# A change to a kernel

A Trainium2 kernel in Tile. Each change is traced through the code before it is run; then its result is given, and at the end why.

## The inputs

From the reference program:

~~~python
D_MODEL = 2048
BATCH = 1
SEQ = 256
DEPTH = 1
RMS_EPS = 1e-6
RWKV_WIDTH = D_MODEL // 2
RWKV_HEAD = 64
RWKV_HEADS = RWKV_WIDTH // RWKV_HEAD
DECAY_RANK = 64
AAA_RANK = 64
GATE_RANK = 160
RWKV_GN_EPS = 64e-5
S5_WIDTH = D_MODEL // 2
S5_GROUP = 16
S5_GROUPS = S5_WIDTH // S5_GROUP
S5_STATE = 64
DT_MIN = 1e-3
DT_MAX = 1e-1
N_GROUPS = 4
EXPERTS_PER_GROUP = 8
N_EXPERTS = N_GROUPS * EXPERTS_PER_GROUP
TOP_K_INNER = 2
D_EXPERT = D_MODEL // 4
RWKV_SPLITS = [RWKV_WIDTH, 2 * RWKV_WIDTH, 3 * RWKV_WIDTH, 3 * RWKV_WIDTH + DECAY_RANK, 3 * RWKV_WIDTH + DECAY_RANK + AAA_RANK]
RWKV_COLS = 3 * RWKV_WIDTH + DECAY_RANK + AAA_RANK + GATE_RANK
IN_SPLITS = [RWKV_COLS, RWKV_COLS + S5_WIDTH, RWKV_COLS + S5_WIDTH + D_MODEL]
IN_COLS = RWKV_COLS + S5_WIDTH + 2 * D_MODEL
kernel_name = "hybrid_rwkv7_s5_hmoe_block"
~~~

The reference program's inputs, by name, type and shape:

~~~text
x: float32 [1, 256, 2048]
norm_mix_g: float32 [1, 2048]
w_in: float32 [1, 2048, 8480]
rwkv_mu: float32 [1, 3360]
rwkv_w0: float32 [1, 1024]
rwkv_w_up: float32 [1, 64, 1024]
rwkv_a0: float32 [1, 1024]
rwkv_a_up: float32 [1, 64, 1024]
rwkv_g_up: float32 [1, 160, 1024]
rwkv_k_k: float32 [1, 1024]
rwkv_k_a: float32 [1, 1024]
rwkv_r_k: float32 [1, 16, 64]
rwkv_ln_w: float32 [1, 1024]
rwkv_ln_b: float32 [1, 1024]
rwkv_w_out: float32 [1, 1024, 2048]
s5_lam_re: float32 [1, 64, 64]
s5_lam_im: float32 [1, 64, 64]
s5_log_step: float32 [1, 64]
s5_b_re: float32 [1, 64, 64, 16]
s5_b_im: float32 [1, 64, 64, 16]
s5_c_re: float32 [1, 64, 16, 64]
s5_c_im: float32 [1, 64, 16, 64]
s5_d: float32 [1, 1024]
s5_w_glu_v: float32 [1, 1024, 2048]
s5_w_glu_g: float32 [1, 1024, 2048]
w_out: float32 [1, 2048, 2048]
norm_ffn_g: float32 [1, 2048]
router_group_w: float32 [1, 2048, 4]
router_group_b: float32 [1, 4]
router_expert_w: float32 [1, 2048, 32]
router_expert_b: float32 [1, 32]
moe_w_gate: float32 [1, 32, 2048, 512]
moe_w_up: float32 [1, 32, 2048, 512]
moe_w_down: float32 [1, 32, 512, 2048]
norm_final_g: float32 [2048]
~~~

## The kernel

This version passes the check below. Parts that the changes do not touch are left out, as marked.

~~~python
import math
from contextlib import ExitStack
import concourse.bass as bass
import concourse.tile as tile
from concourse import mybir
from concourse.masks import make_identity
from concourse._compat import with_exitstack
F32 = mybir.dt.float32
F32R = mybir.dt.float32r
I32 = mybir.dt.int32
AF = mybir.ActivationFunctionType
OP = mybir.AluOpType
AX = mybir.AxisListType
PSUM = bass.MemoryType.PSUM
DRAM = bass.MemoryType.DRAM
T = 256
D = 2048
W = 1024
NE = 32
CAP = 32
RMS_EPS = 1e-6
GN_EPS = 64e-5
C0 = math.exp(-0.5)
MAGIC = 12582912.0
TWO_PI = 2.0 * math.pi
PC = {}
# ... lines 27 to 31 left out
NPC = _o
class Timeline:
    LAT = 0.12
    def __init__(self):
        self.clk = dict.fromkeys(("pe", "dve", "act", "pool", "dma"), 0.0)
        self.wr, self.rd, self.base, self.ring = {}, {}, {}, {}
        self.table = self.rec = None
    def place(self, tag, bufs, t):
        r = self.ring.setdefault(tag, [])
        r.append(t.tensor.name)
        if len(r) > bufs:
            old = r.pop(0)
            self.base[r[-1]] = max([0.0] + [e for d in (self.wr, self.rd) for e, _ in d.get(old, {}).values()])
        return t
    def _cells(self, ap):
        row, n = ap.ap[0]
        row = row or 1 << 30
        p, c = divmod(ap.offset, row)
        ext = sum(st * (k - 1) for st, k in ap.ap[1:])
        nm = ap.tensor.name
        if nm not in self.wr:
            self.wr[nm], self.rd[nm] = {}, {}
        return nm, [(q, x) for q in range(p // 32, (p + n - 1) // 32 + 1) for x in range(c // 32, (c + ext) // 32 + 1)]
    def late(self, aps, d):
        for ap in aps:
            nm, cells = self._cells(ap)
            w = self.wr[nm]
            w.update((x, (w[x][0] + d, "dma")) for x in cells)
    def stamp(self, ap, t):
        nm, cells = self._cells(ap)
        self.wr[nm].update(dict.fromkeys(cells, (t, "dma")))
    def data(self, op):
        eng, t = op.eng, 0.0
        for a in op.ins:
            nm, cells = self._cells(a)
            w = self.wr[nm]
            for x in cells:
                if x in w:
                    t = max(t, w[x][0] + (op.own if w[x][1] == eng else self.LAT))
        for a in op.outs:
            nm, cells = self._cells(a)
            t = max(t, self.base.get(nm, 0.0) + self.LAT)
            for d in (self.wr[nm], self.rd[nm]):
                for x in cells:
                    if x in d and d[x][1] != eng:
                        t = max(t, d[x][0] + self.LAT)
        return t
    def emit(self, op):
        if op.eng is None:
            return op.f()
        c = op.cost
        if op.fn not in (None, AF.Copy, AF.Identity, AF.Square, AF.Abs, self.table):
            self.table = op.fn
            c += 1.28
# ... lines 86 to 96 left out
    def do(self, op):
        if self.rec is None:
            return self.emit(op)
        self.rec.append(op)
class Op:
    def __init__(self, eng, f, cost=0.0, outs=(), ins=(), own=0.0, fn=None, dma=False):
        self.eng, self.f, self.cost, self.outs, self.ins, self.own, self.fn, self.dma = eng, f, cost, outs, ins, own, fn, dma
class Paced:
    def __init__(self, eng, kind, tl):
        self._e, self._k, self._tl = eng, kind, tl
    def __getattr__(self, name):
        f = getattr(self._e, name)
        def g(*a, **k):
            aps = [x for x in a if hasattr(x, "tensor")]
            outs = [k[n] for n in ("out", "accum_out") if k.get(n) is not None]
            if "out" not in k:
                outs.append(aps.pop(0))
            ins = aps + [x for n, x in k.items() if n not in ("out", "accum_out") and hasattr(x, "tensor")]
            n = 1
            for d in outs[-1].shape[1:]:
                n *= d
            own, fn = 0.0, None
            if self._k == "pe":
                if name == "transpose":
                    c = 0.85e-3 * n
                else:
                    r, w = k["rhs"], k["lhsT"]
                    c = 0.42e-3 * n if r.dtype == F32R else 1.68e-3 * max(n, 64)
                    if w.shape[1] <= 64:
                        c *= 0.5 if w.shape[1] == 64 else 0.3
            elif self._k == "act":
                own = 0.1
                c = 0.085 + n * 0.84e-3 + 0.08 * sum(hasattr(k.get(x), "tensor") for x in ("scale", "bias"))
                fn = next((x for x in list(a) + list(k.values()) if isinstance(x, AF)), None)
            elif name == "dma_start":
                c = 1.0
            else:
                fast = name in ("tensor_scalar", "tensor_copy", "memset")
                c = 0.07 + n * (0.52e-3 if fast else 6.3e-3 if name == "reciprocal" else 1.04e-3)
                own = 0.1
            return self._tl.do(Op(self._k, lambda: f(*a, **k), c, outs, ins, own, fn, name == "dma_start"))
        return g
class Stream:
    def __init__(self, gen, tl, prio=0.0):
        self.gen, self.tl, self.prio, self.q, self.live, self.t = gen, tl, prio, [], True, None
    def head(self):
        while True:
            while self.q and self.q[0].eng is None:
                self.q.pop(0).f()
            if self.q or not self.live:
                return self.q[0] if self.q else None
            self.tl.rec, self.t = self.q, None
            try:
                d = next(self.gen)
            except StopIteration:
                d, self.live = None, False
            self.tl.rec = None
            if isinstance(d, str) and not self.q:
                return None
    def run(self):
        n = 1
        while self.q[0].eng == "pe" and n < len(self.q) and self.q[n].eng == "pe":
            n += 1
        return n
    def start(self):
        if self.t is None:
            self.t = max(self.tl.data(o) for o in self.q[:self.run()])
        return max(self.t, self.tl.clk[self.q[0].eng])
    def go(self):
        for _ in range(self.run()):
            self.tl.emit(self.q.pop(0))
        self.t = None
_BLOCKS = (["u%d" % j for j in range(8)] + ["lora", "xg"] + [c + str(j) for c in "rkv" for j in range(8)] +
           ["ga%d" % j for j in range(16)] + ["gb%d" % j for j in range(16)])
@with_exitstack
def hybrid_block(ctx: ExitStack, tc: tile.TileContext, x, win, win32, par, lora, gup, sb, sc, wglu, wro, wout,
                 rw, rb, mgu, md, fing, out):
    nc = tc.nc
    ctx.enter_context(tc.manual_schedule())
    cp = ctx.enter_context(tc.tile_pool(name="cp", bufs=1))
    ar = ctx.enter_context(tc.tile_pool(name="ar", bufs=1))
    psA = ctx.enter_context(ExitStack())
    pm = psA.enter_context(tc.tile_pool(name="pm", bufs=1, space=PSUM))
    sf = psA.enter_context(tc.tile_pool(name="sf", bufs=1))
    sw = psA.enter_context(tc.tile_pool(name="sw", bufs=1))
    pools = [sf]
    dr = ctx.enter_context(tc.tile_pool(name="dr", bufs=1, space=DRAM))
    cnt = [0]
    NA, NB, NW, NX = 18, 3, 2, 4
    live = [0]
    tl = Timeline()
    clk = tl.clk
    act, dve, pe, pool = (Paced(e, n, tl) for e, n in ((nc.scalar, "act"), (nc.vector, "dve"), (nc.tensor, "pe"),
                                                       (nc.gpsimd, "pool")))
    def slot(name, dtype=F32):
        cnt[0] += 1
        live[0] += 1
        assert live[0] <= NA, name
        return ar.tile([128, 2048], dtype, tag="a", bufs=NA, name=f"{name}_{cnt[0]}")
    def half(name, dtype=F32):
        cnt[0] += 1
        return ar.tile([128, 1024], dtype, tag="b", bufs=NB + 1, name=f"{name}_{cnt[0]}")
    def ctl(f):
        tl.do(Op(None, f))
    def free(n=1):
        def f():
            live[0] -= n
        ctl(f)
    def room(n):
        return live[0] + n <= NA
    def stile(shape, tag, bufs=2, dtype=F32):
        cnt[0] += 1
        return pools[0].tile(shape, dtype, tag=tag, bufs=bufs, name=f"{tag}_{cnt[0]}")
    halves = []
    rkv = lambda hf: ["%s%d" % (c, 4 * hf + j) for c in "rkv" for j in range(4)]
    blocks = lambda c, n: ["%s%d" % (c, j) for j in range(n)]
    r0, r1, gb_ = rkv(0), rkv(1), blocks("gb", 16)
    ORDER = (["u0","u1","lora"]+r0[:4]+["u2"]+r0[4:8]+["u3"]+r0[8:]+["u4","xg","w32","u5"]+gb_[:5]+["u6"]+gb_[5:8]+["u7"]+r1+gb_[8:]+blocks("ga",16) + blocks("glu", 16) + blocks("ro", 8))
    for n in ORDER:
        if n == "w32":
            halves.append((win32, 512))
            continue
        w = wglu[int(n[3:])] if n[:3] == "glu" else wro[int(n[2:])] if n[:2] == "ro" else win[_BLOCKS.index(n)]
        halves += [(w[:, 0:1024], 1024), (w[:, 1024:2048], 1024)]
    for n in range(4):
        for kh in range(8):
            halves.append((wout[kh * 256:(kh + 1) * 256, n * 512:(n + 1) * 512].rearrange("(k p) c -> p k c", p=128), 1024))
    etiles = []
    for e in range(NE + 1):
        if e < NE:
            etiles += [mgu[e, t] for t in range(8)]
        if e:
            etiles += [md[e - 1, k * 128:(k + 1) * 128, :] for k in range(4)]
    class Experts:
        def __init__(self):
            self.n = self.pos = self.spare = self.more = 0
            self.t, self.used = {}, []
        def issue(self, upto=10 ** 6, spare=0):
            while self.n < min(upto, len(etiles)) and (self.more or room(1 + spare)):
                x_ = self.more > 0
                if x_:
                    self.more -= 1
                    t = pools[0].tile([128, 2048], F32, tag="wx", bufs=NX, name=f"wx{self.n}")
                else:
                    t = slot("wt")
                nc.sync.dma_start(t, etiles[self.n])
                self.t[self.n] = (t, x_)
                self.n += 1
        def next(self):
            self.issue(self.pos + 1)
            self.pos += 1
            t, x_ = self.t.pop(self.pos - 1)
            self.used.append(x_)
            return t
        def done(self):
            self.more += sum(self.used)
            free(len(self.used) - sum(self.used))
            self.used = []
            self.issue(spare=self.spare)
    xw = Experts()
    class Halves:
        def __init__(self):
            self.pos = self.nd = self.nh = self.ok = self.used = 0
            self.raw, self.hi, self.lo, self.free = {}, {}, {}, []
        def load(self, upto):
            while self.nd < min(upto, len(halves)):
                src, w = halves[self.nd]
                t = half("wr")
                d = t[:, :w] if len(src.shape) == 2 else t.rearrange("p (k c) -> p k c", k=2)
                nc.sync.dma_start(d, src)
                self.raw[self.nd] = t
                clk["dma"] = max(clk["dma"], self.free[self.nd - NB] if self.nd >= NB else 6.0) + 1.5
                tl.stamp(t, clk["dma"] + 2.0)
                self.nd += 1
        def make(self, n, tag):
            w = halves[n][1]
            t = tl.place(tag, NW + 1, sw.tile([128, 1024], F32R, tag=tag, bufs=NW + 1, name=f"{tag}{n}"))
            if w < 1024:
                pool.memset(t[:, w:w + 128].bitcast(F32), 0.0)
            return t, w
        def split(self, n):
# ... lines 278 to 280 left out
            act.copy(t[:, :w], raw[:, :w])
            self.hi[n] = t
            t, w = self.make(n, "wl")
            dve.tensor_tensor(t[:, :w], raw[:, :w], self.hi[n].bitcast(F32)[:, :w], op=OP.subtract)
            self.lo[n] = t
            self.nh += 1
            def f():
                self.free.append(clk["dve"])
                self.ok += 1
            ctl(f)
        def splits(self):
            while self.nh < len(halves):
                while self.nh > self.used + NW:
                    yield "wait"
                self.split(self.nh)
                yield
        def upto(self, n):
            while self.nh < min(n, len(halves)):
                self.split(self.nh)
        def next(self):
            self.pos += 1
            return self.hi.pop(self.pos - 1), self.lo.pop(self.pos - 1)
        def done(self):
            def f():
                self.used += 1
            ctl(f)
    def split(hi, lo, src):
        act.copy(hi, src)
        dve.tensor_tensor(lo, src, hi.bitcast(F32), op=OP.subtract)
    hv = Halves()
    def mm3(ps, w, a, start, stop):
        for i, (x_, y_) in enumerate(((0, 0), (0, 1), (1, 0))):
            pe.matmul(ps, lhsT=w[x_], rhs=a[y_], start=start and i == 0, stop=stop and i == 2)
    xt = [slot("x") for _ in range(2)]
    for i in range(2):
        for h in range(2):
            nc.sync.dma_start(xt[i][:, h * 1024:(h + 1) * 1024], x[i * 128:(i + 1) * 128, h * 1024:(h + 1) * 1024])
    hv.load(NB - 1)
    prm = cp.tile([128, NPC], F32, name="prm")
    nc.gpsimd.dma_start(prm, par)
    def P(n, j=0, w=1):
        return prm[:, PC[n] + j:PC[n] + j + w]
    ident = cp.tile([128, 128], F32, name="ident")
    make_identity(nc, ident)
    jp = half("jp")[:, :128]
    pool.iota(jp, pattern=[[1, 128]], base=0, channel_multiplier=-1, allow_small_or_imprecise_dtypes=True)
    iot = cp.tile([128, T], F32, name="iot")
    pool.iota(iot, pattern=[[1, T]], base=0, channel_multiplier=0, allow_small_or_imprecise_dtypes=True)
    mask = cp.tile([128, 2, 128], F32, name="mask")
    dve.tensor_scalar(mask[:, 0], jp, 0.0, None, op0=OP.is_gt)
    dve.tensor_scalar(mask[:, 1], jp, 0.0, None, op0=OP.is_ge)
    bones = sf.tile([128, 128], F32, name="bones")
# ... lines 333 to 335 left out
    hsel = sf.tile([128, 4, 8], F32, name="hsel")
# ... lines 337 to 340 left out
    hsel_t = sf.tile([8, 4, 128], F32, name="hsel_t")
    cst = cp.tile([128, 8], F32, name="cst")
    for i, v in enumerate((RMS_EPS, GN_EPS, MAGIC, math.pi / 2, 1.0)):
        dve.memset(cst[:, i:i + 1], v)
    act.activation(cst[:, 5:6], cst[:, 0:1], AF.Sqrt)
    c_rms, c_gn, c_magic, c_hpi = (cst[:, i:i + 1] for i in range(4))
    def pmm():
        cnt[0] += 1
        return tl.place("mm", 2, pm.tile([128, 512], F32, tag="mm", bufs=2, name=f"mm_{cnt[0]}"))
    def ps5():
        cnt[0] += 1
        return tl.place("s5", 3, pm.tile([128, 512], F32, tag="s5", bufs=3, name=f"s5_{cnt[0]}"))
    def psd():
        cnt[0] += 1
        return tl.place("sd", 3, pm.tile([128, 512], F32, tag="sd", bufs=3, name=f"sd_{cnt[0]}"))
    hT = [[slot("hT", F32R) for _ in range(2)] for _ in range(2)]
    def hk(k):
        return [t[k // 8][:, (k % 8) * 256:(k % 8 + 1) * 256] for t in hT]
    ps = psd()
    for b in range(4):
        pe.transpose(ps[:8, b * 128:(b + 1) * 128], hsel[:, b], ident)
    dve.tensor_copy(hsel_t.rearrange("p a b -> p (a b)"), ps[:8])
    def rstd(ss, eps_ap, scale):
        r = stile([128, 1], "rs", 4)
        act.activation(r, ss, AF.Sqrt, bias=eps_ap, scale=scale)
        dve.reciprocal(r, r)
        return r
    dvd = sf.tile([128, 64], F32, name="dvd")
# ... lines 369 to 373 left out
    at = lambda k: banks[k // 4 * 2 + k % 2][:, k // 2 % 2 * T:(k // 2 % 2 + 1) * T]
    xs = [slot("sq") for _ in range(2)]
    for i in range(2):
        ss = stile([128, 4], "ss", 2)
        for h in range(2):
            act.activation(xs[i][:, h * 1024:(h + 1) * 1024], xt[i][:, h * 1024:(h + 1) * 1024], AF.Square,
                           accum_out=ss[:, h:h + 1])
            if h == 0:
                dve.tensor_scalar(ss[:, 2:3], ss[:, 0:1], 1.0 / D, RMS_EPS, op0=OP.mult, op1=OP.add)
        r = ss[:, 3:4]
        act.activation(r, ss[:, 1:2], AF.Sqrt, bias=ss[:, 2:3], scale=1.0 / D)
        dve.reciprocal(r, r)
        for g in range(4):
            cs = slice(g * 512, (g + 1) * 512)
            if i and g % 2:
                act.activation(xs[i][:, cs], xt[i][:, cs], AF.Copy, scale=r)
            else:
                dve.tensor_scalar(xs[i][:, cs], xt[i][:, cs], r, None, op0=OP.mult)
        for k in range(16):
            pe.transpose(at(k)[:, i * 128:(i + 1) * 128],
                         xs[i][:, k * 128:(k + 1) * 128], ident)
    for k in range(16):
        if k % 8 == 0:
            hv.upto(k // 8 + 1)
        ps = at(k)
        hi, lo = hk(k)
        act.activation(hi, ps, AF.Copy, scale=P("mixg", k))
        dve.scalar_tensor_tensor(lo, ps, P("mixg", k), hi.bitcast(F32), op0=OP.mult, op1=OP.subtract)
    del xt, xs
    free(4)
    done = set()
    evs, out_ = [], [0]
    def evac(f):
        out_[0] += 1
        ctl(lambda: evs.append(f))
    def evacs():
        def f():
            out_[0] -= 1
        while True:
            if evs:
                evs.pop(0)()
                ctl(f)
                yield
            else:
                yield "wait"
    def finish(*names):
        ctl(lambda: done.update(names))
    def block(acts, ps, ncol=128):
        n, h = len(acts), 8 if ncol == 128 else 16
        for k in range(n):
            if k % h == 0:
                while hv.ok <= hv.pos:
                    yield "wait"
                w = hv.next()
            o = k % h * ncol
            mm3(ps[:, :T], [t[:, o:o + 128] for t in w], acts[k], k == 0, k == n - 1)
# ... lines 430 to 434 left out
    def s5():
# ... lines 436 to 501 left out
        def load_b(kb):
            Bt[kb] = ring[:, 1536 + kb % 2 * 256:1792 + kb % 2 * 256].rearrange("p (a m) -> p a m", a=2)
            pool.dma_start(Bt[kb], sb[:, kb * 256:(kb + 1) * 256].rearrange("p (a m) -> p a m", a=2))
        load_b(0)
        def tables(q):
            E = ring[:, q % 3 * 512:q % 3 * 512 + 512].rearrange("p (a t) -> p a t", a=2)
            act.activation(E[:, 0], iot, AF.Copy, scale=c["fh"][:, q:q + 1])
            act.activation(E[:, 1], iot, AF.Identity, scale=c["f"][:, q:q + 1], bias=c_magic)
            dve.scalar_tensor_tensor(E[:, 0], E[:, 1], MAGIC, E[:, 0], op0=OP.subtract, op1=OP.subtract)
            dve.scalar_tensor_tensor(E[:, 0], iot, c["fl"][:, q:q + 1], E[:, 0], op0=OP.mult, op1=OP.subtract)
            act.activation(E[:, 1], E[:, 0], AF.Identity, bias=c_magic)
            dve.scalar_tensor_tensor(E[:, 0], E[:, 1], MAGIC, E[:, 0], op0=OP.subtract, op1=OP.subtract)
            act.activation(E[:, 1], E[:, 0], AF.Sin, scale=-TWO_PI)
            act.activation(E[:, 0], E[:, 0], AF.Abs)
            act.activation(E[:, 0], E[:, 0], AF.Sin, bias=c_hpi, scale=-TWO_PI)
            return E
        def u_of(kb):
            return St["u"][:, kb * T:(kb + 1) * T]
        def bu_of(q):
            kb, qi = divmod(q, 4)
            bu = ps5()
            if qi == 0 and kb < 7:
                load_b(kb + 1)
            for a in range(2):
                pe.matmul(bu[:, a * T:(a + 1) * T], lhsT=Bt[kb][32 * qi:32 * qi + 32, a],
                          rhs=u_of(kb)[32 * qi:32 * qi + 32], start=True, stop=True)
            return bu
        def out_of(q, pA, pB, yp):
            qi = q % 4
            for i, (cv, r) in enumerate(((CRv, pA[:, :T]), (CRv, pB[:, T:]), (CINv, pB[:, :T]), (CINv, pA[:, T:]))):
                pe.matmul(yp[32 * qi:32 * qi + 32, :T], lhsT=cv[:, q], rhs=r, start=(i == 0), stop=(i == 3))
        def skip_of(kb, yp):
            dve.scalar_tensor_tensor(u_of(kb), u_of(kb), P("sd", kb), yp[:, :T], op0=OP.mult, op1=OP.add)
        Es, bus, prods, yps = {}, {}, {}, {}
        at = dict.fromkeys(("tab", "bu", "mul", "prod", "out"), 0)
        def step(n):
            def f():
                at[n] += 1
            ctl(f)
        def tabs():
            for q in range(32):
                while q > at["prod"] + 2:
                    yield "wait"
                Es[q] = tables(q)
                step("tab")
                yield
# ... lines 548 to 600 left out
    def s5_part(n):
        while "s5" not in St:
            yield "wait"
        yield from St["s5"][n]
    def need(n=1):
        while not room(n):
            yield "wait"
    def rwkv(hf):
# ... lines 609 to 615 left out
        RK, VB = St["rk", hf], St["vb", hf]
# ... lines 617 to 623 left out
        KS = slot("KS")
# ... lines 625 to 639 left out
        SA = slot("SA")
# ... lines 641 to 655 left out
        PI = slot("PI")
        PP, IP = (PI[:, i * 1024:(i + 1) * 1024].rearrange("p (m t) -> p m t", m=8) for i in range(2))
# ... lines 658 to 669 left out
        act.activation(PP, IP, AF.Exp, scale=-C0)
        yield
        act.activation(IP, IP, AF.Exp, scale=C0)
        sfac = stile([128, 4], "sfac")
        act.activation(sfac, fac, AF.Exp, scale=-C0)
        act.activation(mid, mid, AF.Exp, scale=C0)
# ... lines 676 to 683 left out
        AR = slot("AR")
# ... lines 685 to 688 left out
        BK = slot("BK")
# ... lines 690 to 707 left out
        TM = slot("TM")
# ... lines 709 to 715 left out
        VT = [TM[:, 0:512], TM[:, 512:1024]]
        BT, KT = TM[:, 1024:1536], TM[:, 1536:2048]
# ... lines 718 to 731 left out
        def scores(dst, c, which, mk):
            pss = [psd(), psd()]
            for x, (b, ki, a) in enumerate(which):
                for hp in range(2):
                    pr = slice(64 * hp, 64 * hp + 64)
                    o = ki * 1024 + (2 * b + c) * 128
                    pe.matmul(pss[hp][:, x * 128:x * 128 + 128], lhsT=BK[pr, o:o + 128], rhs=ar4[pr, 2 * b + c, a],
                              start=True, stop=True)
            yield
            for hp in range(2):
                dve.tensor_mul(dst[hp].rearrange("p (x t) -> p x t", x=4), pss[hp].rearrange("p (x t) -> p x t", x=4),
                               mask[:, mk:mk + 1].to_broadcast([128, 4, 128]))
        def strict(dst, ki, c):
            yield from scores([dst[:, hp * 512:(hp + 1) * 512] for hp in range(2)], c, [(b, ki, 0) for b in B4], 0)
            yield
        def upto(dst, c):
            for bh in range(2):
                yield from scores([dst[:, (hp * 2 + bh) * 512:(hp * 2 + bh + 1) * 512] for hp in range(2)], c,
                       [(2 * bh + b2, ki, 1) for b2 in range(2) for ki in range(2)], 1)
                yield
        yield
        yield from need()
        AB = slot("AB")
        for c in range(2):
            yield from strict(AB[:, c * 1024:(c + 1) * 1024], 0, c)
        ad = dr.tile([16, 4, 32, 32], F32, tag="ad", bufs=2, name=f"ad{hf}")
        td = dr.tile([64, 1024], F32, tag="td", bufs=2, name=f"td{hf}")
# ... lines 759 to 765 left out
        A_, TT = ts_[:, :1024], ts_[:, 1024:1536]
# ... lines 767 to 788 left out
        TL = ug[:, 1536:].rearrange("p (m t) -> p m t", m=16)
# ... lines 790 to 792 left out
        YY = v_
        pool.memset(Sb, 0.0)
        yield
        for c in range(2):
            m_of = lambda h: (c * 2 + h % 2) * 4 + h // 2
            mat = lambda X, h: X[:, m_of(h) * 128:(m_of(h) + 1) * 128]
            KA = half("KA")
# ... lines 800 to 802 left out
            R = slot("R")
# ... lines 804 to 900 left out
    def heads():
        yield from rwkv(0)
        yield from rwkv(1)
    def shift(dst, ps, mcol, M=128):
        mu = P("mu", mcol)[:M]
        act.activation(dst, ps[:M, :T], AF.Copy, scale=om_mu[:M, mcol:mcol + 1])
        dve.scalar_tensor_tensor(dst[:, 1:], ps[:M, :T - 1], mu, dst[:, 1:], op0=OP.mult, op1=OP.add)
    sg = [[None, None], [None, None]]
    sgd = dr.tile([2, 128, 2048], F32, name="sgd")
    sgj = lambda i, j: sg[i][j // 8][:, (j % 8) * T:(j % 8 + 1) * T]
    def front():
        St["u"] = slot("u")
        St["lw"] = sf.tile([128, T], F32, name="lw")
        St["xg1"] = sf.tile([128, T], F32, name="xg1")
        St["xg2"] = sf.tile([32, T], F32, name="xg2")
        LORA = {"lora": ("lw", 24, AF.Tanh, 128, 64), "xg": ("xg1", 25, AF.Sigmoid, 128, 128),
# ... lines 917 to 939 left out
        def places(n):
            if n in ("r0", "r4"):
                return [("rk", int(n[1:]) // 4), ("vb", int(n[1:]) // 4)]
            return ["sg"] if n[0] == "g" and int(n[2:]) % 8 == 0 else []
# ... lines 944 to 959 left out
            def put(j, pv, pg):
                tg = stile([128, T], "tg")
                act.activation(tg, pg[:, :T], AF.Sigmoid)
                dve.tensor_mul(sgj(1, j), sgj(1, j), tg)
                dve.tensor_mul(sgj(1, j), sgj(1, j), pv[:, :T])
# ... lines 965 to 994 left out
        Y = (slot("Yh", F32R), slot("Yl", F32R))
# ... lines 996 to 1005 left out
        def put_mix(j, ps):
            tg = stile([128, T], "tg")
            dve.tensor_mul(tg, sgj(0, j), ps[:, :T])
            dve.tensor_add(tg, tg, sgj(1, j))
            split(*St["mix"](j), tg)
# ... lines 1011 to 1022 left out
    B_W, B_E, B_S, B_R, B_P, B_Q = 0.5, 0.4, 0.0, 0.5, 0.4, 0.2
# ... lines 1024 to 1029 left out
        for x_ in s5s:
            x_.prio = B_P if behind else B_S
        first = {}
        for x_ in streams:
# ... lines 1034 to 1050 left out
    def A(i, c, w=512):
        return acc[c // 1024][:, i, c % 1024:c % 1024 + w]
    xn = [[slot("xn", F32R) for _ in range(2)] for _ in range(2)]
    rt = slot("rt")
    rwt = rt[:, :576].rearrange("p (k e) -> p k e", k=16)
    nc.gpsimd.dma_start(rwt, rw)
    rbt = cp.tile([128, 36], F32, name="rbt")
    nc.gpsimd.dma_start(rbt, rb.to_broadcast([128, 36]))
    dve.tensor_mul(rwt, rwt, P("ffng", 0, 16)[:, :, None].to_broadcast([128, 16, 36]))
    ssp = cp.tile([128, 2, 4], F32, name="ssp")
    pl = psd()
    def after(n, pss):
        xT = [rt[:, 576 + 512 * i:1088 + 512 * i] for i in range(2)]
        pts = [None, None]
        for i in range(2):
            a = A(i, n * 512)
            dve.tensor_add(a, a, pss[i])
            act.activation(xT[i], a, AF.Square, accum_out=ssp[:, i, n:n + 1])
        yield
        if n < 3:
# ... lines 1071 to 1079 left out
        for i in range(2):
            for j in range(4):
                pe.matmul(pl[:, i * 36:(i + 1) * 36], lhsT=xT[i][:, j * 128:(j + 1) * 128], rhs=rwt[:, 4 * n + j],
                          start=(n == 0 and i == 0 and j == 0), stop=(n == 3 and j == 3), skip_group_check=True)
        yield
        for i in range(2):
            cs = slice(n * 512, (n + 1) * 512)
            split(xn[i][0][:, cs], xn[i][1][:, cs], A(i, n * 512))
    prev = iter(())
    for n in range(4):
        pss = [pmm(), pmm()] if n % 2 else [ps5(), ps5()]
        for kh in range(8):
            hv.upto(hv.pos + NW + 1)
            w = hv.next()
            next(prev, None)
            if kh % 3 == 2:
                xw.issue(xw.n + 1)
            for i in range(2):
                for kk in range(2):
                    k = 2 * kh + kk
                    a = [t[:, i * 128:(i + 1) * 128] for t in mix(k)]
                    wk = [t[:, kk * 512:(kk + 1) * 512] for t in w]
                    for x_, y_ in ((0, 0), (0, 1), (1, 0)):
                        pe.matmul(pss[i], lhsT=a[x_], rhs=wk[y_], start=(k == 0 and x_ + y_ == 0),
                                  stop=(k == 15 and x_ == 1))
        prev = after(n, pss)
    for _ in range(4):
        next(prev)
    free(4)
    rr = cp.tile([128, 2, 1], F32, name="rr")
    dve.tensor_reduce(rr, ssp, axis=AX.X, op=OP.add)
    act.activation(rr, rr, AF.Sqrt, bias=c_rms, scale=1.0 / D)
    dve.reciprocal(rr, rr)
    lg = cp.tile([128, 2, 36], F32, name="lg")
    for i in range(2):
        dve.scalar_tensor_tensor(lg[:, i], pl[:, i * 36:(i + 1) * 36], rr[:, i], rbt, op0=OP.mult, op1=OP.add)
    next(prev, None)
    free()
    psA.close()
# ... lines 1119 to 1121 left out
    pq = psB.enter_context(tc.tile_pool(name="pq", bufs=1, space=PSUM))
    pools[0] = psB.enter_context(tc.tile_pool(name="sB", bufs=1))
    def pst(tag, bufs, shape=(128, 512)):
        cnt[0] += 1
        return pq.tile(list(shape), F32, tag=tag, bufs=bufs, name=f"{tag}_{cnt[0]}")
    xw.more = NX
    xw.issue(spare=2)
    onesm = stile([128, 128], "onesm", 1, F32)
    pool.memset(onesm, 1.0)
    R = lambda n, w: stile([128, 2] + list(w), "ro_" + n, 1)
    bc = lambda ap, *w: ap.to_broadcast([128, 2] + list(w))
    def first_max(src, w, nm):
        m = R(nm + "m", [1])
        dve.tensor_reduce(m, src, axis=AX.X, op=OP.max)
        eq = R(nm + "e", [w])
        dve.tensor_tensor(eq, src, bc(m, w), op=OP.is_lt)
        dve.scalar_tensor_tensor(eq, eq, 100.0, bc(iot[:, None, 0:w], w), op0=OP.mult, op1=OP.add)
        ix = R(nm + "i", [1])
        dve.tensor_reduce(ix, eq, axis=AX.X, op=OP.min)
        oh = R(nm + "o", [w])
        dve.tensor_tensor(oh, bc(iot[:, None, 0:w], w), bc(ix, w), op=OP.is_equal)
        return m, oh
# ... lines 1144 to 1164 left out
    dve.tensor_mul(asg.rearrange("p i (g e) -> p i g e", g=4), bc(ohs[:, :, None, :], 4, 8), g48)
    pp = pst("tr", 2)
    pe.matmul(pp[:, 0:32], lhsT=mask[:, 0], rhs=asg[:, 0], start=True, stop=True)
    pe.matmul(pp[:, 32:64], lhsT=onesm, rhs=asg[:, 0], start=True, stop=False)
    pe.matmul(pp[:, 32:64], lhsT=mask[:, 0], rhs=asg[:, 1], start=False, stop=True)
    pos = R("pos", [32])
    dve.scalar_tensor_tensor(pos, pp[:, 0:64].rearrange("p (i e) -> p i e", i=2), 1.0, asg, op0=OP.add, op1=OP.mult)
    dve.tensor_scalar(pos, pos, 1.0, None, op0=OP.subtract)
    gts = R("gts", [32])
    gtr = R("gtr", [32, 2])
    ovd = dr.tile([128, 2, NE], F32, name="ovd")
    def weights():
# ... lines 1177 to 1199 left out
        return ov2
    G8, S4 = {}, {}
    identr = stile([128, 128], "identr", 1, F32R)
    act.copy(identr, ident)
    def gather(b):
        while not room(2):
            yield
        xw.spare = 0
        xg = [slot("xg") for _ in range(2)]
        oh = [stile([128, 8, CAP], "oh%d" % i, 1, F32R) for i in range(2)]
# ... lines 1210 to 1214 left out
        for d2 in range(8):
            ps = pst("tr", 2)
            for dd in range(2):
                d = 2 * d2 + dd
                for i in range(2):
                    for x_ in range(2):
                        pe.matmul(ps[:, dd * 256:(dd + 1) * 256], lhsT=xn[i][x_][:, d * 128:(d + 1) * 128],
                                  rhs=oh[i].rearrange("p a b -> p (a b)"), start=(i + x_ == 0), stop=(i + x_ == 2))
            for dd in range(2):
                d = 2 * d2 + dd
                act.activation(xg[d // 8][:, (d % 8) * 256:(d % 8 + 1) * 256], ps[:, dd * 256:(dd + 1) * 256],
                               AF.Copy, scale=P("ffng", d))
            yield
    def spread(q):
        oh = [stile([128, 4, 4, CAP], "ohr%d" % i, 1, F32R) for i in range(2)]
        for i in range(2):
            pb = pos[:, i, 4 * q:4 * q + 4][:, :, None, None].to_broadcast([128, 4, 4, CAP])
            dve.tensor_tensor(oh[i], iot[:, None, None, 0:CAP].to_broadcast([128, 4, 4, CAP]), pb, op=OP.is_equal)
        yield
        lt = lambda e, i: oh[i][:, e].rearrange("p a b -> p (a b)")
        gs = stile([128, 4, 2], "gs", 3)
        ot = half("ogT", F32R).rearrange("p (e t) -> p e t", e=4)
        S4[q] = gs, ot
        ps = pst("tr", 2)
        for e in range(4):
            for i in range(2):
                pe.matmul(ps[:, 2 * e:2 * e + 2], lhsT=lt(e, i).bitcast(F32), rhs=gtr[:, i, 4 * q + e],
                          start=(i == 0 and e == 0), stop=(i == 1), skip_group_check=True)
        dve.tensor_copy(gs.rearrange("p e x -> p (e x)"), ps[:, 0:8])
        yield
        for e in range(4):
            ps = pst("tr", 2)
            for i in range(2):
                pe.matmul(ps[:, i * 128:(i + 1) * 128], lhsT=lt(e, i), rhs=identr, start=True, stop=True)
            act.copy(ot[:, e], ps[:, :T])
            yield
    ssf = cp.tile([128, 2, 2], F32, name="ssf")
    fin = {}
    def finish(i, h):
        a = A(i, h * 1024, 1024)
        act.activation(fin["sq"], a, AF.Square, accum_out=ssf[:, i, h:h + 1])
        if h == 0:
            dve.tensor_mul(fin["o"][i][:, 0:1024], a, fin["g"][:, 0:1024])
    def store():
        r = stile([128, 2, 1], "rl")
        dve.tensor_reduce(r, ssf, axis=AX.X, op=OP.add)
        act.activation(r, r, AF.Sqrt, bias=c_rms, scale=1.0 / D)
        dve.reciprocal(r, r)
        for h in range(2):
            for i in range(2):
                o = fin["o"][i][:, h * 1024:(h + 1) * 1024]
                if h:
                    dve.scalar_tensor_tensor(o, A(i, 1024, 1024), r[:, i], fin["g"][:, 1024:2048], op0=OP.mult, op1=OP.mult)
                else:
                    act.activation(o, o, AF.Copy, scale=r[:, i])
                nc.sync.dma_start(out[i * 128:(i + 1) * 128, h * 1024:(h + 1) * 1024], o)
    def scatter(e, i, ys):
        ps = pst("sc", 1, (128, 2048))
        for x_ in range(2):
            for c in range(4):
                pr = slice(32 * c, 32 * c + 32)
                pe.matmul(ps[:, c * 512:(c + 1) * 512], lhsT=S4[e // 4][1][pr, e % 4, i * 128:(i + 1) * 128],
                          rhs=ys[pr, x_ * 512:(x_ + 1) * 512], start=(x_ == 0), stop=(x_ == 1))
        for h in range(2):
            a = A(i, h * 1024, 1024)
            dve.tensor_add(a, a, ps[:, h * 1024:(h + 1) * 1024])
        if i == 0:
            todo.append((scatter, e, 1, ys))
        if e == NE - 1:
            for h in range(2):
                finish(i, h)
    def down(e, hT_):
        g = S4[e // 4][0][:, e % 4, 0:1]
        yp = pst("y", 1)
        for k in range(4):
            wd = xw.next()
            lt = hT_[:, (k % 2) * 64 + (k // 2) * 32:(k % 2) * 64 + (k // 2) * 32 + 32]
            for c in range(4):
                pe.matmul(yp[32 * c:32 * c + 32, :], lhsT=lt, rhs=wd[:, c * 512:(c + 1) * 512],
                          start=(k == 0), stop=(k == 3), skip_group_check=True)
            xw.done()
            back()
        ys = half("ys", F32R)
        act.activation(ys[:, 0:512], yp, AF.Copy, scale=g)
        dve.scalar_tensor_tensor(ys[:, 512:1024], yp, g, ys.bitcast(F32)[:, 0:512], op0=OP.mult, op1=OP.subtract)
        todo.append((scatter, e, 0, ys))
    todo = []
    def back():
        fs, todo[:] = todo[::-1], []
        for f, *a in fs:
            f(*a)
    def beside(b):
        while at_e[0] % 8 < 1:
            yield
        yield from spread(2 * b + 1)
        while at_e[0] % 8 < 4:
            yield
        if b < 3:
            xw.spare = 2
            yield from gather(b + 1)
            yield from spread(2 * b + 2)
    gq = gather(0)
    next(gq)
    ov2 = weights()
    hd_, hT_ = None, None
    at_e = [0]
    for e in range(NE + 1):
        at_e[0] = e
        if e == 10:
            pov = pst("tr", 2)
            pe.matmul(pov[:, 0:1], lhsT=onesm, rhs=ov2, start=True, stop=True)
            ovn = stile([128, 1], "ovn", 1)
            dve.tensor_scalar(ovn, pov[:, 0:1], 0.0, float(NE), op0=OP.is_gt, op1=OP.mult)
            ovi = stile([128, 1], "ovi", 1, I32)
            dve.tensor_copy(ovi, ovn)
            nov = nc.values_load(ovi[0:1, 0:1], min_val=0, max_val=NE)
        if e == NE - 3:
            xw.spare = 1
        if e == NE - 2:
            xw.spare = 0
            fin["g"], f1 = slot("fg"), half("f1")
            for h in range(2):
                nc.gpsimd.dma_start(f1[32 * h:32 * h + 1], fing[:, h * 1024:(h + 1) * 1024])
        if e == NE - 1:
            for n in range(4):
                ps, h = pst("tr", 2), 32 * (n // 2)
                pe.matmul(ps, lhsT=onesm[h:h + 1], rhs=f1[h:h + 1, n % 2 * 512:(n % 2 + 1) * 512], start=True, stop=True)
                act.copy(fin["g"][:, n * 512:(n + 1) * 512], ps)
        if e < NE:
            xg = G8[e // 8]
            lh = lambda k: xg[k // 8][:, (k % 8) * 256 + (e % 8) * 32:(k % 8) * 256 + (e % 8) * 32 + 32]
            gu = pst("gu", 1)
            for kt in range(8):
                if e == 0:
                    next(gq)
                w = xw.next()
                for kk in range(2):
                    for c in range(4):
                        pe.matmul(gu[32 * c:32 * c + 32, 0:256], lhsT=lh(2 * kt + kk),
                                  rhs=w[:, kk * 1024 + c * 256:kk * 1024 + (c + 1) * 256],
                                  start=(kt + kk == 0), stop=(kt == 7 and kk == 1), skip_group_check=True)
                if kt % 2 and e:
                    next(gq, None)
                xw.done()
                back()
            if e == 0:
                for _ in gq:
                    pass
                for _ in spread(0):
                    pass
                gq = beside(0)
            if e % 8 == 7:
                for _ in gq:
                    pass
                gq = beside(e // 8 + 1) if e < NE - 1 else iter(())
                free(2)
            hd = stile([128, 256], "hd", 1)
            hi_ = slice(64, 128)
            r = S4[e // 4][0][:, e % 4, 1:2]
            act.activation(hd[hi_], gu[0:64, 0:256], AF.Silu, scale=r[0:64])
            dve.scalar_tensor_tensor(hd[hi_], gu[hi_, 0:256], r[hi_], hd[hi_], op0=OP.mult, op1=OP.mult)
        else:
            act.activation(ovn, c_rms, AF.Sqrt)
            fin["sq"], fin["o"] = half("sq"), [slot("o") for _ in range(2)]
        if e:
            down(e - 1, hT_)
        if e < NE:
            hps = pst("tr", 2)
            for j in range(2):
                pe.transpose(hps[:, j * 64:(j + 1) * 64], hd[hi_, j * 128:(j + 1) * 128], ident[hi_, 64:128])
            hT_ = stile([128, 128], "hT_", 1)
            act.copy(hT_, hps[:, 0:128])
    while todo:
        back()
    store()
    with tc.If(nov > 0):
        h2 = [slot("h2") for _ in range(2)]
        dg = half("dg")[:, :256].rearrange("p (i t) -> p i t", i=2)
        for i in range(2):
            dve.tensor_scalar(dg[:, i], ident, rr[:, i], None, op0=OP.mult)
        for d in range(16):
            ps = pst("tr", 2)
            for i in range(2):
                for x_ in range(2):
                    pe.matmul(ps[:, i * 128:(i + 1) * 128], lhsT=xn[i][x_].bitcast(F32)[:, d * 128:(d + 1) * 128],
                              rhs=dg[:, i], start=(x_ == 0), stop=(x_ == 1))
            act.activation(h2[d // 8][:, (d % 8) * 256:(d % 8 + 1) * 256], ps[:, :256], AF.Copy, scale=P("ffng", d))
        free(4)
    with tc.For_i(0, nov, 1) as ev:
        gt = stile([128, 2], "ogt", 1)
        nc.sync.dma_start(gt[:, :, None], ovd[:, :, bass.ds(ev, 1)])
        hid = slot("ohid")
        wts = [slot("owt") for _ in range(4)]
        for f in range(4):
            pgu = pst("gu", 1)
            for ti in range(2):
                wt = wts[(2 * f + ti) % 4]
                for t in range(8):
                    nc.sync.dma_start(wt[:, t * 256:(t + 1) * 256].rearrange("p (k c) -> p k c", k=2),
                                      mgu[bass.ds(ev, 1), t].rearrange("e p (k c) -> p (e k) c", k=2)
                                      [:, :, ti * 512 + f * 128:ti * 512 + (f + 1) * 128])
                for k in range(16):
                    pe.matmul(pgu[:, ti * 256:(ti + 1) * 256], lhsT=wt[:, k * 128:(k + 1) * 128],
                              rhs=h2[k // 8][:, (k % 8) * 256:(k % 8 + 1) * 256], start=(k == 0), stop=(k == 15))
            hf_ = hid[:, f * 256:(f + 1) * 256]
            act.activation(hf_, pgu[:, 0:256], AF.Silu)
            dve.tensor_mul(hf_, hf_, pgu[:, 256:512])
        wd = [slot("owd") for _ in range(4)]
        for f in range(4):
            nc.sync.dma_start(wd[f], md[bass.ds(ev, 1)].rearrange("e (f p) c -> p (e f) c", p=128)[:, f, :])
        for i in range(2):
            for n in range(4):
                ps = pst("tr", 2)
                for f in range(4):
                    pe.matmul(ps, lhsT=hid[:, f * 256 + i * 128:f * 256 + i * 128 + 128],
                              rhs=wd[f][:, n * 512:(n + 1) * 512], start=(f == 0), stop=(f == 3))
                a = A(i, n * 512)
                dve.scalar_tensor_tensor(a, ps, gt[:, i:i + 1], a, op0=OP.mult, op1=OP.add)
        free(9)
    with tc.If(nov > 0):
        for i in range(2):
            for h in range(2):
                finish(i, h)
        store()
def _lay_out(inputs):
    import numpy as np
    f = {k: np.asarray(v) for k, v in inputs.items()}
    win = f["w_in"][0].reshape(16, 128, 8480)
    r0, k0, v0, lo, xg, u0, ga, gb = 0, 1024, 2048, 3072, 3200, 3360, 4384, 6432
    starts = [u0 + 128 * j for j in range(8)] + [lo, xg]
    for base, n in ((r0, 8), (k0, 8), (v0, 8), (ga, 16), (gb, 16)):
        starts += [base + 128 * j for j in range(n)]
    W1 = np.empty((66, 128, 16, 128), np.float32)
    for i, s in enumerate(starts):
        W1[i] = win[:, :, s:s + 128].transpose(1, 0, 2)
    w32 = win[:, :, 3328:3360].transpose(1, 0, 2).reshape(128, 512)
    col = lambda a: a.reshape(-1, 128).T
    mu = f["rwkv_mu"][0]
    mucols = np.zeros((128, 27), np.float32)
    mucols[:, :26] = mu[:3328].reshape(26, 128).T
    mucols[:32, 26] = mu[3328:]
    stc = lambda a: a.reshape(32, 128).T
    lst = np.repeat(f["s5_log_step"][0][:, None], 64, axis=1)
    par = np.concatenate([col(f["norm_mix_g"][0]), col(f["norm_ffn_g"][0]), mucols,
                          col(f["rwkv_w0"][0]), col(f["rwkv_a0"][0]), col(f["rwkv_k_k"][0]),
                          col(f["rwkv_k_a"][0]), col(f["rwkv_r_k"][0].reshape(-1)), col(f["rwkv_ln_w"][0]),
                          col(f["rwkv_ln_b"][0]), col(f["s5_d"][0]), stc(f["s5_lam_re"][0]),
                          stc(f["s5_lam_im"][0]), stc(lst)], axis=1)
    lora = np.concatenate([f["rwkv_w_up"][0], f["rwkv_a_up"][0]], axis=0)
    sb = np.zeros((4, 2, 16, 8, 2, 2, 64), np.float32)
    scm = np.zeros((2, 64, 2, 32, 2, 16), np.float32)
    for a, (bn, cn) in enumerate((("s5_b_re", "s5_c_re"), ("s5_b_im", "s5_c_im"))):
        b_ = f[bn][0].reshape(8, 4, 2, 64, 16)
        c_ = f[cn][0].reshape(32, 2, 16, 64)
        for gl in range(2):
            sb[:, gl, :, :, a, gl, :] = b_[:, :, gl].transpose(1, 3, 0, 2)
            scm[gl, :, a, :, gl, :] = c_[:, gl].transpose(2, 0, 1)
    gl_ = np.stack([f["s5_w_glu_v"][0], f["s5_w_glu_g"][0]])
    wglu = gl_.reshape(2, 8, 128, 16, 128).transpose(3, 2, 0, 1, 4).reshape(16, 128, 2048)
    wro = f["rwkv_w_out"][0].reshape(8, 128, 8, 2, 128).transpose(2, 1, 3, 0, 4).reshape(8, 128, 2048)
    rwm = np.concatenate([f["router_group_w"][0], f["router_expert_w"][0]], axis=1)
    rbm = np.concatenate([f["router_group_b"][0], f["router_expert_b"][0]])[None]
    mgu = np.stack([f["moe_w_gate"][0], f["moe_w_up"][0]], axis=2)
    mgu = mgu.reshape(32, 8, 2, 128, 2, 512).transpose(0, 1, 3, 2, 4, 5)
    return dict(x=f["x"][0], win=W1.reshape(66, 128, 2048), win32=w32, par=par, lora=lora, gup=f["rwkv_g_up"][0],
                sb=sb.reshape(128, 2048), sc=scm.reshape(128, 2048), wglu=wglu, wro=wro, wout=f["w_out"][0],
                rw=rwm.reshape(16, 128, 36).transpose(1, 0, 2), rb=rbm, mgu=mgu.reshape(32, 8, 128, 2048), md=f["moe_w_down"][0], fing=f["norm_final_g"][None])
_OUTS = [((T, D), "float32")]
def kernel(**inputs):
    import numpy as _np
    import concourse.bacc as _bacc
    import concourse.tile as _tile
    from concourse import mybir as _mybir
    from concourse.bass_utils import run_bass_kernel_spmd as _run
    nc = _bacc.Bacc("TRN2", target_bir_lowering=False, num_devices=1)
    arrays, args = {}, {}
    for name, a in _lay_out(inputs).items():
        a = _np.ascontiguousarray(a)
        arrays[f"in_{name}_dram"] = a
        args[name] = nc.dram_tensor(f"in_{name}_dram", a.shape, _mybir.dt.from_np(a.dtype), kind="ExternalInput").ap()
    shape, dtype = _OUTS[0]
    args["out"] = nc.dram_tensor("out_0_dram", shape, _mybir.dt.from_np(_np.dtype(dtype)), kind="ExternalOutput").ap()
    with _tile.TileContext(nc) as tc:
        hybrid_block(tc, **args)
    r = _run(nc, [arrays], core_ids=[0])
    return r.results[0]["out_0_dram"].reshape(1, T, D)
~~~

## The check

Each version is built for the chip and then run in the instruction-level simulator with its race detector on. The run must end, and the outputs must be finite and agree with the reference within bounds. A version can fail by a data race, a semaphore race, a deadlock, NaN or inf, wrong values, a read of memory that it has not written, or a refusal by the build. The simulator fills memory that was never written with NaN and refuses most reads of bytes that still belong to an earlier tile. Tile gives a tile its slot at its first write; tiles of one tag take their slots in the order in which the code first writes them, while other ready work may be reordered; a deadlock over slots is found when the kernel is built.

## Change 1, to the kernel above

~~~diff
--- before.py
+++ after.py
@@ -170,7 +170,7 @@
            ["ga%d" % j for j in range(16)] + ["gb%d" % j for j in range(16)])
 @with_exitstack
 def hybrid_block(ctx: ExitStack, tc: tile.TileContext, x, win, win32, par, lora, gup, sb, sc, wglu, wro, wout,
-                 rw, rb, mgu, md, fing, out):
+                 rw, rb, mgu, md, mdl, fing, out):
     nc = tc.nc
     ctx.enter_context(tc.manual_schedule())
     cp = ctx.enter_context(tc.tile_pool(name="cp", bufs=1))
@@ -226,7 +226,7 @@
         if e < NE:
             etiles += [mgu[e, t] for t in range(8)]
         if e:
-            etiles += [md[e - 1, k * 128:(k + 1) * 128, :] for k in range(4)]
+            etiles += [md[e - 1, k * 128:(k + 1) * 128, :] if e < NE else mdl[k] for k in range(4)]
     class Experts:
         def __init__(self):
             self.n = self.pos = self.spare = self.more = 0
@@ -1248,13 +1248,13 @@
                 pe.matmul(ps[:, i * 128:(i + 1) * 128], lhsT=lt(e, i), rhs=identr, start=True, stop=True)
             act.copy(ot[:, e], ps[:, :T])
             yield
-    ssf = cp.tile([128, 2, 2], F32, name="ssf")
+    ssf = cp.tile([128, 2, 4], F32, name="ssf")
     fin = {}
-    def finish(i, h):
-        a = A(i, h * 1024, 1024)
-        act.activation(fin["sq"], a, AF.Square, accum_out=ssf[:, i, h:h + 1])
-        if h == 0:
-            dve.tensor_mul(fin["o"][i][:, 0:1024], a, fin["g"][:, 0:1024])
+    def finish(i, c):
+        a = A(i, c * 512)
+        act.activation(fin["sq"][:, :512], a, AF.Square, accum_out=ssf[:, i, c:c + 1])
+        if c < 3:
+            dve.tensor_mul(fin["o"][i][:, c * 512:(c + 1) * 512], a, fin["g"][:, c * 512:(c + 1) * 512])
     def store():
         r = stile([128, 2, 1], "rl")
         dve.tensor_reduce(r, ssf, axis=AX.X, op=OP.add)
@@ -1262,12 +1262,14 @@
         dve.reciprocal(r, r)
         for h in range(2):
             for i in range(2):
-                o = fin["o"][i][:, h * 1024:(h + 1) * 1024]
+                o = [fin["o"][i][:, c * 512:(c + 1) * 512] for c in (2 * h, 2 * h + 1)]
+                act.activation(o[0], o[0], AF.Copy, scale=r[:, i])
                 if h:
-                    dve.scalar_tensor_tensor(o, A(i, 1024, 1024), r[:, i], fin["g"][:, 1024:2048], op0=OP.mult, op1=OP.mult)
+                    dve.scalar_tensor_tensor(o[1], A(i, 1536), r[:, i], fin["g"][:, 1536:], op0=OP.mult, op1=OP.mult)
                 else:
-                    act.activation(o, o, AF.Copy, scale=r[:, i])
-                nc.sync.dma_start(out[i * 128:(i + 1) * 128, h * 1024:(h + 1) * 1024], o)
+                    dve.tensor_scalar(o[1], o[1], r[:, i], None, op0=OP.mult)
+                nc.sync.dma_start(out[i * 128:(i + 1) * 128, h * 1024:(h + 1) * 1024],
+                                  fin["o"][i][:, h * 1024:(h + 1) * 1024])
     def scatter(e, i, ys):
         ps = pst("sc", 1, (128, 2048))
         for x_ in range(2):
@@ -1280,9 +1282,6 @@
             dve.tensor_add(a, a, ps[:, h * 1024:(h + 1) * 1024])
         if i == 0:
             todo.append((scatter, e, 1, ys))
-        if e == NE - 1:
-            for h in range(2):
-                finish(i, h)
     def down(e, hT_):
         g = S4[e // 4][0][:, e % 4, 0:1]
         yp = pst("y", 1)
@@ -1298,6 +1297,35 @@
         act.activation(ys[:, 0:512], yp, AF.Copy, scale=g)
         dve.scalar_tensor_tensor(ys[:, 512:1024], yp, g, ys.bitcast(F32)[:, 0:512], op0=OP.mult, op1=OP.subtract)
         todo.append((scatter, e, 0, ys))
+    def down_last(hT_):
+        while todo:
+            back()
+        e = NE - 1
+        g = S4[e // 4][0][:, e % 4, 0:1]
+        ys = half("ys", F32R)
+        for c in range(4):
+            wd, yp = xw.next(), pst("tr", 2)
+            for k in range(4):
+                lt = hT_[:, (k % 2) * 64 + (k // 2) * 32:(k % 2) * 64 + (k // 2) * 32 + 32]
+                for x_ in range(4):
+                    pe.matmul(yp[32 * x_:32 * x_ + 32, 0:128], lhsT=lt,
+                              rhs=wd[:, k * 512 + x_ * 128:k * 512 + (x_ + 1) * 128],
+                              start=(k == 0), stop=(k == 3), skip_group_check=True)
+            xw.done()
+            hi, lo = (ys[:, x_ * 512 + c * 128:x_ * 512 + (c + 1) * 128] for x_ in range(2))
+            act.activation(hi, yp[:, 0:128], AF.Copy, scale=g)
+            dve.scalar_tensor_tensor(lo, yp[:, 0:128], g, hi.bitcast(F32), op0=OP.mult, op1=OP.subtract)
+            for i in range(2):
+                ps = pst("gu" if i else "y", 1)
+                for n, v in enumerate((hi, lo)):
+                    for x_ in range(4):
+                        pr = slice(32 * x_, 32 * x_ + 32)
+                        pe.matmul(ps[:, x_ * 128:(x_ + 1) * 128], lhsT=S4[e // 4][1][pr, e % 4, i * 128:(i + 1) * 128],
+                                  rhs=v[pr], start=(n + x_ == 0), stop=(n == 1 and x_ == 3), skip_group_check=True)
+                a = A(i, c * 512)
+                dve.tensor_add(a, a, ps)
+            for i in range(2):
+                finish(i, c)
     todo = []
     def back():
         fs, todo[:] = todo[::-1], []
@@ -1376,7 +1404,9 @@
         else:
             act.activation(ovn, c_rms, AF.Sqrt)
             fin["sq"], fin["o"] = half("sq"), [slot("o") for _ in range(2)]
-        if e:
+        if e == NE:
+            down_last(hT_)
+        elif e:
             down(e - 1, hT_)
         if e < NE:
             hps = pst("tr", 2)
@@ -1384,8 +1414,6 @@
                 pe.transpose(hps[:, j * 64:(j + 1) * 64], hd[hi_, j * 128:(j + 1) * 128], ident[hi_, 64:128])
             hT_ = stile([128, 128], "hT_", 1)
             act.copy(hT_, hps[:, 0:128])
-    while todo:
-        back()
     store()
     with tc.If(nov > 0):
         h2 = [slot("h2") for _ in range(2)]
@@ -1433,8 +1461,8 @@
         free(9)
     with tc.If(nov > 0):
         for i in range(2):
-            for h in range(2):
-                finish(i, h)
+            for c in range(4):
+                finish(i, c)
         store()
 def _lay_out(inputs):
     import numpy as np
@@ -1478,7 +1506,8 @@
     mgu = mgu.reshape(32, 8, 2, 128, 2, 512).transpose(0, 1, 3, 2, 4, 5)
     return dict(x=f["x"][0], win=W1.reshape(66, 128, 2048), win32=w32, par=par, lora=lora, gup=f["rwkv_g_up"][0],
                 sb=sb.reshape(128, 2048), sc=scm.reshape(128, 2048), wglu=wglu, wro=wro, wout=f["w_out"][0],
-                rw=rwm.reshape(16, 128, 36).transpose(1, 0, 2), rb=rbm, mgu=mgu.reshape(32, 8, 128, 2048), md=f["moe_w_down"][0], fing=f["norm_final_g"][None])
+                rw=rwm.reshape(16, 128, 36).transpose(1, 0, 2), rb=rbm, mgu=mgu.reshape(32, 8, 128, 2048), md=f["moe_w_down"][0],
+                mdl=f["moe_w_down"][0, 31].reshape(4, 128, 4, 512).transpose(2, 1, 0, 3).reshape(4, 128, 2048), fing=f["norm_final_g"][None])
 _OUTS = [((T, D), "float32")]
 def kernel(**inputs):
     import numpy as _np
~~~

### Trace

**Step 1. The hunks in order.**
- Signature: new DRAM input `mdl`.
- `etiles`: the last four weight tiles (e = 32) come from `mdl[k]`, shape [128, 2048]; the count is unchanged.
- `ssf` grows to [128, 2, 4]. `finish(i, c)` works on 512 columns, writes `fin["sq"][:, :512]`, and writes `fin["o"]` for c < 3.
- `store`: four 512-column pieces per i, split between ScalarE and VectorE; the DMA is unchanged in shape.
- `scatter`: the `finish` calls for e = 31 are removed.
- `down_last`: new. It uses PSUM tags "tr" (2 bufs), "y" (1), "gu" (1), SBUF tag "b" (`ys`), `S4[7]`, `hT_`, `acc`.
- Main loop: e = 32 calls `down_last`; the trailing `while todo` moves into it.
- Overflow branch: `finish` runs for c = 0..3.
- `_lay_out`: builds `mdl`.

**Step 2. Layout of `mdl`.** `moe_w_down[0, 31]` is [512, 2048]. The reshape (4, 128, 4, 512) gives (k, p, c, j), and the transpose (2, 1, 0, 3) gives (c, p, k, j). So `mdl[c][p, k*512 + j]` = W[k*128 + p, c*512 + j]. The read `wd[:, k * 512 + x_ * 128 : ...]` is row block k, output columns c*512 + x_*128 onward. For c = 3, k = 3, x_ = 3 it is columns 1920:2048, in bounds. `lt` has the same expression as in `down`, and row block k pairs with it as before.

**Step 3. The `yp` matmuls.** Each x_ writes partitions 32x_..32x_+32, columns 0:128, with `start=(k == 0)`. Can one start clear another group's bits? The Trainium skill, "PSUM — Partial Sum Buffer", states that a first matmul clears bits over the bank only on the quadrants it writes. Each x_ owns one quadrant, so the four groups are independent. The operands span 128 partitions, so these are column tiles within one row tile, which may share a bank. After k = 3, `yp[:, 0:128]` is fully written, and that is exactly the range read by `act.activation(hi, yp[:, 0:128], ...)` and by the VectorE `lo` instruction.

**Step 4. `hi` and `lo`.** `hi` = `ys[:, c*128 : ...]` and `lo` = `ys[:, 512 + c*128 : ...]`. For c = 0 these are 0:128 and 512:640; for c = 3 they are 384:512 and 896:1024. Each is written before the matmul that reads it. The `lo` instruction has one PSUM tensor input, which is legal. The scale `g` is applied on all four quadrants; `spread` replicates the one-hot four times (`[128, 4, 4, CAP]`), so `gs` holds the gate on each quadrant.

**Step 5. The scatter matmuls: values.** `ps = pst("gu" if i else "y", 1)` has the default shape (128, 512), which is 2 KiB per partition, one bank. The issue order with n = 0 is:
- x_ = 0: `pr` 0:32, out `ps[:, 0:128]`, start.
- x_ = 1: `pr` 32:64, out 128:256, no start.
- x_ = 2: `pr` 64:96, out 256:384.
- x_ = 3: `pr` 96:128, out 384:512.

Then n = 1 repeats the four with `lo`. The single start writes 128 partitions and clears the whole bank's bits. The next three find their bits clear and overwrite, and n = 1 accumulates. As arithmetic in issue order this is right, and column x_*128 + j maps to `A(i, c*512)` correctly.

**Step 6. The scatter matmuls: banks.** Do these matmuls collide in PSUM? `lhsT=S4[...][pr, ...]` and `rhs=v[pr]` start at partitions 0, 32, 64, 96. The Trainium skill, "TensorE: Matmul & The Clock Gate", states that the row tile follows the operands' start partition and that such K = 32 matmuls run concurrently, starting a few ns apart. All four write all 128 output partitions, so every quadrant of one bank is written by four row tiles at once.

The Trainium skill, "PSUM — Partial Sum Buffer", states that different row tiles may not access one bank at the same time, that software must synchronise them, and that two such writes raise the collision error at four or more fp32 columns. Here each writes 128 columns.

Does a line order them? They follow one another on TensorE with nothing between them. Tile gives two TensorE instructions queue order only, which is insufficient across row tiles. `skip_group_check=True` is named for the accumulation-group check and adds no wait.

The existing `scatter` avoids this. Its tile is `pst("sc", 1, (128, 2048))` and row tile c writes `ps[:, c * 512:(c + 1) * 512]`, its own bank. `scores` likewise gives each `hp` its own tile through `pss = [psd(), psd()]`. The new code folds four row tiles into one bank. The conflict is met at c = 0, i = 0, between x_ = 0 and x_ = 1, and it repeats on all eight tiles.

**Step 7. Slots.** "tr" takes one tile per c, and each is released after `lo` is written. "y" was last used by `down(30)`, whose readers are already issued. "gu" was last read by the `hd` instructions of e = 31. Each new `ps` is read by `dve.tensor_add(a, a, ps)` before the next one of its tag, so PSUM shows no cycle and no new bank.

Tag "b" has 4 bufs and is counted by first write. Live on entry are `ot` of `S4[7]` and `ys` of expert 30. `ys` of expert 29 was freed by the `back()` calls of e = 31, and `f1` after the e = 31 matmuls. `while todo: back()` issues both scatters of expert 30 first. The new `ys` and then `sq` are written. The peak is `ot`, `ys`(30), `ys`(31), `sq`, which is 4 and fits. The order differs from `tile()` order no more than before, when `ys` was also written ahead of `sq`.

**Step 8. Weight tiles and `o`.** `xw.next()` and `xw.done()` run four times each, matching four `mdl` tiles. The `o` slots are now first written at c = 0, while three weight tiles may still be live. `slot("o")` counts them in `live` before `down_last` starts, under `assert live[0] <= NA`, so the slots are reserved.

**Step 9. `finish` and `store`.** `ssf[:, i, c]` is written for all 8 pairs before `tensor_reduce`. `o` columns 0:1536 are written by `finish`. In `store`, h = 0 scales c = 0 (ScalarE) and c = 1 (VectorE). h = 1 scales c = 2 and writes c = 3 from `A(i, 1536)` times `r` times `g`. Every column is scaled once. `finish(i, c)` follows the last add to `A(i, c*512)`, since expert 30 was drained first. The overflow branch rewrites `o` from `acc` before scaling. `A(i, 512)` gives 512:1024 of `acc[0]`, in range.

**Step 10. Left-out lines.** The tail of `emit` and the definition of `acc` are left out; the finding rests on the printed matmuls.

**Step 11. Weighing.** Layout, coverage and slots close. One fault stands: four row-tile matmuls written back to back into the single bank of `ps` in `down_last`, present on every schedule. No earlier failure was found, and wrong sums would only follow from this conflict. The forecast is a PSUM bank conflict reported as a data race; a refusal of the same conflict by the build is the less likely form.

Verdict before the run: it fails with a data race (chance of passing: 10 in 100).

### Result

The version failed with a data race.

~~~text
PsumBankConflict: PSUM bank conflict (core 0): PE WRITE(y_1318_14021) and the earlier PE WRITE(y_1318_14021) both use PSUM bank 3, partitions 0-31, and nothing orders them: the earlier instruction is PE instruction #9161 and engine PE is only synchronized with PE instructions through #9160. PSUM collision: two Tensor Engine matmuls from different row tiles (stationary operands at SBUF partitions 0 and 32, tiling mode 32x128) write the same PSUM bank quadrant (partitions 0-127 and 0-127) without ordering. The PE array runs different row tiles of one tiling mode concurrently; on trn2 this is NRT error 1004 (PSUM_COLLISION) at 4 or more fp32 columns per matmul and silently wrong sums at 1-2 columns.
Prior Instruction I-14022 :  PE Matmult wait:S[Activation_49]>=876 out=[dt.float32@y_1318_14021_set:[[512, 128], [1, 128]]] in=[dt.float32r@ys_1316_14001_set:[[1024, 32], [1, 128]], dt.float32r@ogT_1195_13040_set+768:[[1024, 32], [1, 128]]] start_tensor_calc=True stop_tensor_calc=False tile_size=(32, 128) tile_position=(0, 0) 
Current Instruction I-14023 :  PE Matmult out=[dt.float32@y_1318_14021_set+128:[[512, 128], [1, 128]]] in=[dt.float32r@ys_1316_14001_set+32768:[[1024, 32], [1, 128]], dt.float32r@ogT_1195_13040_set+33536:[[1024, 32], [1, 128]]] start_tensor_calc=False stop_tensor_calc=False tile_size=(32, 128) tile_position=(32, 0) 
~~~

## Trying a fix

Step 6 found this fault: I-14022 and I-14023 are x_ = 0 and 1 into `y_1318`, bank 3, at tile positions (0, 0) and (32, 0). Each row tile needs its own bank; tag "sc" already reserves four, covering both values of i.

~~~diff
--- before.py
+++ after.py
@@ -1317,12 +1317,12 @@
             dve.scalar_tensor_tensor(lo, yp[:, 0:128], g, hi.bitcast(F32), op0=OP.mult, op1=OP.subtract)
             for i in range(2):
-                ps = pst("gu" if i else "y", 1)
+                ps = pst("sc", 1, (128, 2048))
                 for n, v in enumerate((hi, lo)):
                     for x_ in range(4):
                         pr = slice(32 * x_, 32 * x_ + 32)
-                        pe.matmul(ps[:, x_ * 128:(x_ + 1) * 128], lhsT=S4[e // 4][1][pr, e % 4, i * 128:(i + 1) * 128],
-                                  rhs=v[pr], start=(n + x_ == 0), stop=(n == 1 and x_ == 3), skip_group_check=True)
-                a = A(i, c * 512)
-                dve.tensor_add(a, a, ps)
+                        pe.matmul(ps[:, x_ * 512:x_ * 512 + 128], lhsT=S4[e // 4][1][pr, e % 4, i * 128:(i + 1) * 128],
+                                  rhs=v[pr], start=(n == 0), stop=(n == 1))
+                a = A(i, c * 512).rearrange("p (x t) -> p x t", x=4)
+                dve.tensor_add(a, a, ps.rearrange("p (x t) -> p x t", x=4)[:, :, 0:128])
             for i in range(2):
                 finish(i, c)
~~~

Row tile x_ now writes only bank x_ of `ps`, and each bank opens one group with `hi` and closes it with `lo`. The add reads exactly the four written 128-column ranges. PSUM stays at eight banks: "tr" 2, "y" 1, "gu" 1, "sc" 4. The single "sc" slot is reused after each add, without a cycle. The strided view and a fault hidden later in `finish` or `store` are the remaining, small risks. Chance of passing: 90 in 100.

The patched version passed the check.

The pass confirms that one bank per row tile removes the conflict; it was not run on a chip. The patch cures the fault. The separate "y" and "gu" tiles are given up: both values of i share the one "sc" slot, so the matmuls of i = 1 wait for the add of i = 0. No other printed place needs the same mending. The overflow branch is not shown to have run.

## Why change 1 failed

The rule that decides the case stands in the message and in the PSUM page cited in Step 6: different row tiles of one tiling mode run concurrently and may not write one bank and quadrant unordered, and disjoint columns do not help. Before the change, `ps[:, c * 512:(c + 1) * 512]` in a four-bank tile protected `scatter`. A chip would be harmed: at 128 columns both sources give error 1004.

The trace in hindsight. Step 6 decided it, naming c = 0, i = 0 and x_ = 0 against x_ = 1. The result settles the doubt of Step 11 about a refusal by the build: the build passed and the simulator reported the conflict. The patched version keeps the lines of Steps 2 to 4, 8 and 9, so its simulator pass supports those checks, apart from the overflow branch of Step 9, which runs only under `tc.If(nov > 0)` and is not shown to have run. The index `A(i, 512)` in Step 9 rested on the left-out definition of `acc`, which Step 10 noted; the pairing of `hT_` with row block k in Step 2 rested on the expression in `down`.

To carry over. When a change narrows or swaps the PSUM tile of matmuls whose operands start at different 32-partition offsets, work out the bank and output partitions of each row tile. Different row tiles of one tiling mode that write a common quadrant need separate banks, or a wait or an explicit drain between them, since disjoint columns of one bank still collide.
